# A change to a kernel

A Trainium2 kernel in raw Bass. Each change is traced through the code before it is run; then its result is given, and at the end why.

## The inputs

From the reference program:

~~~python
D_MODEL = 2048
BATCH = 1
SEQ = 256
DEPTH = 1
N_META = 16
D_MIX = D_MODEL
D_SC = D_MIX // 2
D_CF = D_MIX - D_SC
SC_WIDTH = 3
CF_WIDTH = 31
D_IN = 3 * D_SC + 2 * D_CF
D_FF = 5632
FFN_RES_SCALE = 0.5
EPS = 1e-6
kernel_name = "hymba_parallel_shortconv_conformer_macaron"
_drawn_inputs = setup_inputs
def setup_inputs(seed: int = 0) -> dict:
    key = jax.random.key(seed)
    ks = jax.random.split(key, 24)
    f32 = jnp.float32
    nrm = lambda k, shape, scale: (jax.random.normal(k, shape, f32) * scale).astype(f32)
    gain = lambda k, shape: 1.0 + 0.05 * jax.random.normal(k, shape, f32)
    L = DEPTH
    return {
        "x": jax.random.normal(ks[0], (BATCH, SEQ, D_MODEL), f32),
        "meta_tokens": nrm(ks[1], (N_META, D_MODEL), 1.0),
        "ffn1_norm": gain(ks[2], (L, D_MODEL)),
        "ffn1_w_gate": nrm(ks[3], (L, D_MODEL, D_FF), D_MODEL ** -0.5),
        "ffn1_w_up": nrm(ks[4], (L, D_MODEL, D_FF), D_MODEL ** -0.5),
        "ffn1_w_down": nrm(ks[5], (L, D_FF, D_MODEL), D_FF ** -0.5),
        "mix_norm": gain(ks[6], (L, D_MODEL)),
        "w_in": nrm(ks[7], (L, D_MODEL, D_IN), D_MODEL ** -0.5),
        "b_in": nrm(ks[8], (L, D_IN), 0.02),
        "conv_sc_w": nrm(ks[9], (L, SC_WIDTH, D_SC), SC_WIDTH ** -0.5),
        "conv_cf_w": nrm(ks[10], (L, CF_WIDTH, D_CF), CF_WIDTH ** -0.5),
        "conv_cf_b": nrm(ks[11], (L, D_CF), 0.02),
        "ln_cf_g": gain(ks[12], (L, D_CF)),
        "ln_cf_b": nrm(ks[13], (L, D_CF), 0.02),
        "w_out": nrm(ks[14], (L, D_MIX, D_MODEL), D_MIX ** -0.5),
        "ffn2_norm": gain(ks[15], (L, D_MODEL)),
        "ffn2_w_gate": nrm(ks[16], (L, D_MODEL, D_FF), D_MODEL ** -0.5),
        "ffn2_w_up": nrm(ks[17], (L, D_MODEL, D_FF), D_MODEL ** -0.5),
        "ffn2_w_down": nrm(ks[18], (L, D_FF, D_MODEL), D_FF ** -0.5),
        "final_norm": gain(ks[19], (D_MODEL,)),
    }
def setup_inputs(seed=0):
    import zlib
    import numpy as np
    out = dict(_drawn_inputs(seed))
    spreads = {}
    factors = {'b_in': 2.828, 'conv_cf_b': 4.561, 'ln_cf_g': 2.959, 'ln_cf_b': 8.0, 'ffn2_norm': 3.503}
    for name, (base, spread) in spreads.items():
        noise = np.random.default_rng([zlib.crc32(name.encode()), seed]).standard_normal(out[name].shape)
        drawn = base * np.exp(spread * noise) if base else spread * noise
        out[name] = __import__('jax').numpy.asarray(drawn.astype(out[name].dtype))
    for name, factor in factors.items():
        out[name] = (out[name] * factor).astype(out[name].dtype)
    return out
~~~

## The kernel

This version passes the check below. Parts that the changes do not touch are left out, as marked.

~~~python
from contextlib import ExitStack
import concourse.bass as bass
from concourse import mybir
ALU = mybir.AluOpType
ACT = mybir.ActivationFunctionType
F32 = mybir.dt.float32
F32R = mybir.dt.float32r
P = 128
EPS = 1e-6
BLOCK = 1024
RING = 4
BANK = 512
SET = 4
def build(nc, x, meta_tokens, ffn1_norm, ffn1_w_gate, ffn1_w_up, ffn1_w_down, mix_norm, w_in, b_in,
          conv_sc_w, conv_cf_w, conv_cf_b, ln_cf_g, ln_cf_b, w_out,
          ffn2_norm, ffn2_w_gate, ffn2_w_up, ffn2_w_down, final_norm, out):
    D = x.shape[2]
    SEQ = x.shape[1]
    META = meta_tokens.shape[0]
    T = META + SEQ
    FF = ffn1_w_gate.shape[2]
    KD = D // P
    KF = FF // P
    DS = conv_sc_w.shape[2]
    KS = DS // P
    SCW = conv_sc_w.shape[1]
    CFW = conv_cf_w.shape[1]
    PAD = CFW - 1 - META
    HALVES = SEQ // P
    ALL = slice(0, T)
    KEPT = slice(META, T)
    G_FF = KF // 2
    G_D = KD // SET
    G_MIX = KS // 2
    G_B = KS // SET
    N_GU = 2 * KD // 4
    N_DOWN = KF // 2
    N_B = KD // 2
    N_OUT = KS // 2
# ... lines 40 to 49 left out
    before = {b[0]: a[0] for a, b in zip(sizes, sizes[1:])}
    with ExitStack() as ctx:
        def sb(name, shape, dt=F32):
            return ctx.enter_context(nc.sbuf_tensor(name, shape, dt))
        def sem(name):
            return ctx.enter_context(nc.semaphore(name))
        ps = ctx.enter_context(nc.psum_tensor("ps", [P, 2 * SET, BANK], F32))
        ROW_BLOCK, BUFFER = T, 4 * T
        sb("to_rows", [P, (192 - nc.sbuf_base) % 256 // 32 * 8])
        x_at = nc.sbuf_base
        sb("x_region", [P, 2 * KD * T])
        a_at = nc.sbuf_base
        sb("a_region", [P, 2 * KF * T])
        gain1 = sb("gain1", [P, KD])
        raw = [sb(f"raw{i}", [P, BLOCK]) for i in range(RING)]
        w_at = nc.sbuf_base
        sb("w_region", [P, 2 * RING * BUFFER])
        assert w_at % 256 == 0 and x_at % 256 == a_at % 256 == 192 and 4 * BUFFER % 256 == 0
        sq = sb("sq", [P, 2, T])
        step = sb("step", [P, 2, T])
        sq_sum = step[:, 0, :]
        rstd = sb("rstd", [P, T])
        tok = sb("tok", [P, 4, HALVES])
        tok_sums = sb("tok_sums", [P, HALVES, G_D])
        t12 = sb("t12", [P, 4, T])
        t1, t2 = t12[:, 0:2, :], t12[:, 2:4, :]
        res = sb("res", [P, KD, T])
        par = sb("par", [P, 4, P])
        ident = sb("ident", [P, P])
        ones = sb("ones", [P, P])
        x_sums, meta_sum = tok[:, 0:3, :].rearrange("p s h -> p h s"), tok[:, 3, 0:1]
        def at(name, offset, shape, dt=F32):
            return nc.alloc_sbuf_tensor_at(name, shape, dt, offset=offset)
        x_hi = at("x_hi", x_at, [P, KD, T], F32R)
        x_lo = at("x_lo", x_at + 4 * KD * T, [P, KD, T], F32R)
        x2_hi = at("x2_hi", x_at + 0, [P, KD, SEQ], F32R)
        x2_lo = at("x2_lo", x_at + 0 + 4 * KD * SEQ, [P, KD, SEQ], F32R)
        def weights(name, rows, pitch, shift):
            n = BLOCK // rows
            lead = shift(0) % 32 // 4
            both = [[at(f"{name}_{part}{s}", w_at + 4 * (BUFFER * (RING * b + s) - lead) + shift(s),
                        [P, rows, pitch], F32R)[:, :, lead:lead + n] for s in range(RING)]
                    for b, part in enumerate(("hi", "lo"))]
            assert all(shift(s) + 4 * ((rows - 1) * pitch + n) <= 4 * BUFFER for s in range(RING))
            return both
        NEAR = SEQ + -(-(SCW - 1) // 4) * 4
        w_rows = weights("w_rows", 4, ROW_BLOCK, lambda s: 0)
# ... lines 97 to 109 left out
        def block_weights(phase, g, i):
            s = slot(phase, g, i)
            if phase in ("gu1", "ag"):
                both = w_rows if isinstance(g, int) and g == 0 else w_class[i // 2]
            elif phase == "down1":
                a, b = down_rows[i]
                both = w_same[a % 4] if b == a + 4 else w_next[a % 4]
            elif phase == "b":
                both = w_kept[b_rows[i][0] % 4]
            else:
                both = w_class[0] if phase in ("cv", "gu2") else w_same[0]
            return both[0][s], both[1][s]
        def raw_rows(phase, s):
            return raw[s][:, :].rearrange("p (c n) -> p c n", c=4 if phase in ("gu1", "ag", "cv", "gu2") else 2)
# ... lines 124 to 144 left out
        ln_sum = at("ln_sum", ln_at, [P, SEQ])
# ... lines 146 to 148 left out
        PRODUCTS = 6
# ... lines 150 to 160 left out
        def param(name, i):
            if name == "ffn1":
                return gain1[:, i:i + 1]
            return par[:, 0, row0[name] + i:row0[name] + i + 1]
        def bias_in(i):
            return par[:, 1, i:i + 1]
        def cf_tap(k, c):
            row = k * KS + c
            return par[:, 2 + row // P, row % P:row % P + 1]
        raw_loaded = [sem(f"raw_loaded{i}") for i in range(RING)]
        hi_ready = sem("hi_ready")
        lo_ready = sem("lo_ready")
        block_used = sem("block_used")
        emptied = sem("emptied")
        gain_loaded, gain_turned, gain_ready = sem("gain_loaded"), sem("gain_turned"), sem("gain_ready")
        par_loaded, x_loaded = sem("par_loaded"), [sem(f"x_loaded{i}") for i in range(4)]
        meta_loaded, meta_turned, meta_ready = sem("meta_loaded"), sem("meta_turned"), sem("meta_ready")
        first_hi, first_lo, x_squared = sem("first_hi"), sem("first_lo"), sem("x_squared")
        first_loaded = [sem("first_loaded0"), sem("first_loaded1")]
        ones_set, ident_zero, ident_set = sem("ones_set"), sem("ident_zero"), sem("ident_set")
        par_turned, par_ready, x_turned = sem("par_turned"), sem("par_ready"), sem("x_turned")
        gain_of = {"start": "ffn1", "down1": "mix", "out_cf": "ffn2"}
        xhi_ready, xlo_ready, sq_ready, sum_ready, stats_done, var_ready, sd_ready, newton = (
            {n: sem(f"{what}_{n}") for n in gain_of}
            for what in ("xhi_ready", "xlo_ready", "sq_ready", "sum_ready", "stats_done", "var_ready",
                         "sd_ready", "newton"))
        silu_ready, prod_ready, ahi_ready, alo_ready = (
            {n: sem(f"{what}_{n}") for n in ("gu1", "gu2")}
            for what in ("silu_ready", "prod_ready", "ahi_ready", "alo_ready"))
        pad_set, sig_ready, z_ready = sem("pad_set"), sem("sig_ready"), sem("z_ready")
        c_ready, cv_ready, sc_step = sem("c_ready"), sem("cv_ready"), sem("sc_step")
        cf_step, ln_added = sem("cf_step"), sem("ln_added")
        cf_first, cf_second, cf_product = sem("cf_first"), sem("cf_second"), sem("cf_product")
        sc_first = sem("sc_first")
# ... lines 195 to 199 left out
        ysc_ready, ysc_hi, ysc_lo = sem("ysc_ready"), sem("ysc_hi"), sem("ysc_lo")
        ln_mean_done, ln_mu_set, centred = sem("ln_mean_done"), sem("ln_mu_set"), sem("centred")
        ln_sq, ln_var_sum, ln_var_done = sem("ln_sq"), sem("ln_var_sum"), sem("ln_var_done")
        ln_folded, gain_halved = sem("ln_folded"), sem("gain_halved")
        ln_var, ln_sd, ln_newton, normed = sem("ln_var"), sem("ln_sd"), sem("ln_newton"), sem("normed")
# ... lines 205 to 209 left out
        def before_block(phase, g, i):
            return block0[phase] + i + n_blocks[phase] * g
        def slot(phase, g, i):
            return (n_blocks[phase] * g + i) % RING if isinstance(g, int) else i % RING
        def turn(phase, g, i):
            if isinstance(g, int):
                return (block0[phase] + n_blocks[phase] * g + i) // RING
            return (block0[phase] + i) // RING + n_blocks[phase] // RING * g
        def banks_before(phase, g):
            return KD + SET * group0[phase] + SET * g
        def previous(phase, g):
            if not isinstance(g, int) or g > 0:
                return phase, g - 1
            return (before[phase], n_groups[before[phase]] - 1) if phase in before else ("", 0)
        def over_all_but_two(engine, phase, body):
            n = n_groups[phase]
            body(0, 0)
            body(1, 1)
            if n > SET:
                with engine.Fori(2, n, 2) as g:
                    body(g, 0)
                    body(g + 1, 1)
            else:
                for g in range(2, n):
                    body(g, g % 2)
        def over_groups(engine, phase, body):
            n = n_groups[phase]
            body(0, 0)
            if n > SET:
                with engine.Fori(1, n - 1, 2) as g:
                    body(g, 1)
                    body(g + 1, 0)
            else:
                for g in range(1, n - 1):
                    body(g, g % 2)
            if n > 1:
                body(n - 1, 1)
        width = {"gu1": T, "down1": T, "ag": T, "cv": NEAR, "b": SEQ, "out_sc": SEQ, "out_cf": SEQ,
                 "gu2": SEQ, "down2": SEQ}
        def tokens(phase):
            return slice(T - width[phase], T)
        STEPS = CFW - 1
# ... lines 252 to 260 left out
        def steps_after(phase, b):
            if phase not in spread or b >= len(spread[phase]):
                return []
            q = first_step[phase] + sum(spread[phase][:b])
            return [(*divmod(i, STEPS), i) for i in range(q, min(q + spread[phase][b], STEPS * KS // 2))]
        out_pieces = [slice(g * BANK, (g + 1) * BANK) for g in range(G_D)]
        wide_pieces = [slice(g * 2 * BANK, (g + 1) * 2 * BANK) for g in range(G_D // 2)]
        HALF_BLOCK = slice(0, 2), slice(2, 4)
# ... lines 269 to 271 left out
            def load_meta():
                for h in range(HALVES):
                    meta_half = meta_tokens[:, h * (D // 2):(h + 1) * (D // 2)]
                    sp.dma_start(m_rows[:, h, :],
                                 meta_half.rearrange("t (c p) -> c t p", p=P)).then_inc(meta_loaded, 16)
            def load_x(i):
                cols = slice(i * (D // 4), (i + 1) * (D // 4))
                sp.dma_start(x_tok[:, :, cols],
                             x[0, :, cols].rearrange("(h p) d -> p h d", p=P)).then_inc(x_loaded[i], 16)
            def load_first(src):
                dst = raw[0][:, :].rearrange("p (c n) -> p c n", c=4)
                for half in range(2):
                    sp.dma_start(dst[:, 2 * half:2 * half + 2, :],
                                 src[:, 2 * half:2 * half + 2, :]).then_inc(first_loaded[half], 16)
                    if half == 0:
                        load_meta()
            def load(phase, g, i, src, n):
                ahead, s = before_block(phase, g, i), slot(phase, g, i)
                if not isinstance(ahead, int) or ahead >= RING:
                    sp.wait_ge(lo_ready, ahead - (RING - 1))
                sp.dma_start(raw[s][:, :].rearrange("p (c n) -> p c n", n=n), src).then_inc(raw_loaded[s], 16)
            def paired(phase, wa, wb, col_a, col_b):
                rows = [w.rearrange("(q c p) n -> q p c n", c=4, p=P) for w in (wa, wb)]
                every_fourth = [w.rearrange("(c q p) n -> q p c n", q=4, p=P) for w in (wa, wb)]
                def body(g, parity):
                    for i in range(n_blocks[phase]):
                        if phase == "gu1" and isinstance(g, int) and g == 0:
                            for q in {0: (0,), 2: (1,), 4: (2, 3)}.get(i, ()):
                                load_x(q)
                        apart = phase in ("gu1", "ag") and not (isinstance(g, int) and g == 0)
                        src = (every_fourth if apart else rows)[i % 2][
                            i // 2, :, :, bass.ds(g * 256 + (col_a, col_b)[i % 2], 256)]
                        if phase == "gu1" and isinstance(g, int) and g == 0 and i == 0:
                            load_first(src)
                        else:
                            load(phase, g, i, src, 256)
                over_groups(sp, phase, body)
            def single(phase, w, first_row):
                rows = w.rearrange("(k c p) n -> k p c n", c=2, p=P)
                def body(g, parity):
                    for i in range(n_blocks[phase]):
                        load(phase, g, i, rows[first_row // (2 * P) + i, :, :, bass.ds(g * 512, 512)], 512)
                        if phase == "down2" and g == 0 and i == RING:
                            sp.wait_ge(block_used, block0["down2"])
                            sp.dma_start(gain_tok[:, :], final_norm.unsqueeze(0).broadcast_to([P, D])
                                         ).then_inc(gain_spread, 16)
                over_groups(sp, phase, body)
            def pairs(phase, w, row_pairs):
                rows = w.rearrange("(k p) n -> p k n", p=P)
                for g in range(n_groups[phase]):
                    for i, (a, b) in enumerate(row_pairs):
                        load(phase, g, i, rows[:, a:b + 1:b - a, bass.ds(g * 512, 512)], 512)
# ... lines 324 to 360 left out
        def _(pe):
            def turn_pair(q):
                if q % 2 == 0:
                    pe.wait_ge(x_loaded[q // 2], 16)
                if q >= 3:
                    pe.wait_ge(emptied, 2 * (q - 2))
                for c in (2 * q, 2 * q + 1):
                    for h in range(HALVES):
                        at_col = c % 2 * SEQ + h * P
                        m = pe.transpose(ps[:, 4 + q % 3, at_col:at_col + P], x_tok[:, h, c * P:(c + 1) * P],
                                         ident[:, :])
                m.then_inc(x_turned, 2)
            def start_between(i):
                if i in (0, 1, 3):
                    for q in {0: (2, 3), 1: (4, 5), 3: (6, 7)}[i]:
                        turn_pair(q)
                if i == 5:
                    pe.wait_ge(par_loaded, 16 * (len(rows0) + 4))
                    pe.wait_ge(emptied, KD)
                    for s in range(4):
                        pe.transpose(ps[:, 4, s * P:s * P + n_rows[s]], par_rows[0:n_rows[s], s, :],
                                     ident[0:n_rows[s], 0:n_rows[s]]).then_inc(par_turned, 1)
            pe.wait_ge(ones_set, 1)
            def keep_warm(n):
                for _ in range(n):
                    pe.matmul(ps[:, 0, 0:P], ones[:, :], ones[:, :], start=True, stop=True)
            keep_warm(7)
            pe.wait_ge(ident_set, 1)
            pe.wait_ge(gain_loaded, 16)
            pe.transpose(ps[:, 3, 0:KD], gain_rows[:, :], ident[0:KD, 0:KD]).then_inc(gain_turned, 1)
            keep_warm(3)
            turn_pair(0)
            pe.wait_ge(meta_loaded, 16 * HALVES)
            for h in range(HALVES):
                m = pe.transpose(ps[:, 7, h * P:(h + 1) * P], m_rows[:, h, :], ident[:, :])
            m.then_inc(meta_turned, 1)
            turn_pair(1)
            keep_warm(4)
            def product(bank, n, w_high, w_low, act_high, act_low, first, last):
                dst = ps[:, bank, 0:n]
                pe.matmul(dst, w_high, act_high, start=first, stop=False)
                pe.matmul(dst, w_high, act_low, start=False, stop=False)
                return pe.matmul(dst, w_low, act_high, start=False, stop=last)
            def start_group(phase, g):
                if phase != "gu1" or not isinstance(g, int) or g > 0:
                    pe.wait_ge(emptied, banks_before(phase, g) - SET)
            def start_block(phase, g, i):
                pe.wait_ge(lo_ready, before_block(phase, g, i) + 1)
            def square_sums(norm, phase):
                pe.wait_ge(sum_ready[norm], 5 if norm == "start" else KD)
                pe.matmul(ps[:, 7, 0:width[phase]], ones[:, :], sq_sum[:, tokens(phase)],
                          start=True, stop=True).then_inc(stats_done[norm], 1)
                pe.wait_ge(stats_done[norm], 1)
            def paired(phase, norm):
                toks = tokens(phase)
                def body(g, parity):
                    first_group = isinstance(g, int) and g == 0
                    start_group(phase, g)
                    if norm and isinstance(g, int) and g == 1:
                        pe.wait_ge(var_ready[norm], 1)
                        if norm == "start":
                            pe.wait_ge(par_ready, 4)
                    for i in range(n_blocks[phase]):
                        s = slot(phase, g, i)
                        opening = norm == "start" and first_group
                        if opening and i == 0:
                            pe.wait_ge(first_lo, 1)
                        else:
                            start_block(phase, g, i)
                        w_hi, w_lo = block_weights(phase, g, i)
                        for j, c in ([(j, c) for j in range(2) for c in range(4)] if phase in ("cv", "gu2")
                                     else [(j, c) for c in range(4) for j in range(2)]):
                                k = i // 2 + 4 * c if phase in ("gu1", "ag") and not first_group else 4 * (i // 2) + c
                                if norm and first_group and i % 2 == 0 and j == 0:
                                    pe.wait_ge(xlo_ready[norm], k + 1)
                                if opening and i == 0 and c == 2 and j == 0:
                                    start_block(phase, g, i)
                                cols = slice(j * P, (j + 1) * P)
                                bank = SET * parity + 2 * (i % 2) + j
                                moving = ((x2_hi[:, k, :], x2_lo[:, k, :]) if phase == "gu2"
                                          else (x_hi[:, k, toks], x_lo[:, k, toks]))
                                m = product(bank, width[phase], w_hi[:, c, cols], w_lo[:, c, cols],
                                            *moving, k == 0, k == KD - 1)
                        m.then_inc(block_used, 1)
                        if norm and first_group and i == (6 if norm == "start" else 3):
                            square_sums(norm, phase)
                        if norm == "start" and first_group:
                            start_between(i)
                over_groups(pe, phase, body)
# ... lines 450 to 482 left out
            def last_group(g):
# ... lines 484 to 487 left out
                def half_block(i, h):
                        s = slot("down2", g, i)
                        toks = slice(h * P, (h + 1) * P)
                        dst = ps[:, HALVES * g + h, :]
                        for c in range(2):
                            k = 2 * i + c
                            w_high, w_low = (w[:, c, :] for w in block_weights("down2", g, i))
                            a_hi, a_lo = a_of["gu2"]
                            pe.matmul(dst, a_hi[:, k, toks], w_high, start=k == 0, stop=False)
                            pe.matmul(dst, a_lo[:, k, toks], w_high, start=False, stop=False)
                            m = pe.matmul(dst, a_hi[:, k, toks], w_low, start=False, stop=k == KF - 1)
                        return m
                split = N_DOWN - RING if g == G_D - 1 else N_DOWN
                for i in range(split):
# ... lines 502 to 507 left out
                    if i == N_DOWN // 2 and g < G_D - 1:
                        if g == 0:
                            pe.wait_ge(emptied, banks_before("down2", 0))
                        for h in range(HALVES):
                            for j in range(SET):
                                m = pe.transpose(ps[:, HALVES * (g + 1) + h, j * P:(j + 1) * P],
                                                 res[:, SET * g + j, META + h * P:META + (h + 1) * P], ident[:, :])
                            m.then_inc(res_turned, 1)
                    if i == N_DOWN // 2 and g == G_D - 1:
                        pe.wait_ge(ident_doubled, 1)
                        for h in range(HALVES):
                            for j in range(SET):
                                pe.matmul(ps[:, HALVES * g + h, j * P:(j + 1) * P],
                                          res[:, SET * g + j, META + h * P:META + (h + 1) * P], ident[:, :],
                                          start=False, stop=False)
                if split < N_DOWN:
                    for h in range(HALVES):
                        for i in range(split, N_DOWN):
                            if h == 0:
                                start_block("down2", g, i)
                            m = half_block(i, h)
                        m.then_inc(tile_done, 1)
            def layernorm_sums(b):
                if b == 6:
                    pe.wait_ge(ln_added, KS)
                    pe.wait_ge(emptied, banks_before("out_sc", 1))
                    pe.matmul(ps[:, 0, SEQ:2 * SEQ], ones[:, :], ln_sum[:, :],
                              start=True, stop=True).then_inc(ln_mean_done, 1)
                    pe.wait_ge(ln_mean_done, 1)
                if b == 10:
                    pe.wait_ge(ln_var_sum, 1)
                    pe.wait_ge(emptied, banks_before("out_sc", 2))
                    pe.matmul(ps[:, SET, SEQ:2 * SEQ], ones[:, :], ln_sum[:, :],
                              start=True, stop=True).then_inc(ln_var_done, 1)
                    pe.wait_ge(ln_var_done, 1)
                if b == 7:
                    pe.wait_ge(ln_mu_set, 1)
                if b == 11:
                    pe.wait_ge(ln_var, 1)
            paired("gu1", "start")
            for g in range(G_D):
                pairs_group("down1", g, down_rows, a1_hi, a1_lo)
            paired("ag", "down1")
            paired("cv", None)
            for g in range(G_B):
                pairs_group("b", g, b_rows, x_hi, x_lo)
            pe.wait_ge(block_used, block0["out_sc"])
            for g in range(G_D):
                single_group("out_sc", g, g % 2, y_hi, y_lo, 0, slice(0, SEQ), KS,
                             ysc_lo, lambda i: i + 1, layernorm_sums)
            for g in range(G_D):
                single_group("out_cf", g, g % 2, y_hi, y_lo, KS, slice(0, SEQ), KS,
                             ycf_lo, lambda i: i // 2 + 1)
            paired("gu2", "out_cf")
# ... lines 562 to 564 left out
        def _(act):
            act.dma_start(gain_rows[0:KD, :], ffn1_norm[0].rearrange("(r p) -> r p", p=P)).then_inc(gain_loaded, 16)
            def high(phase, g, i):
                s = slot(phase, g, i)
                act.wait_ge(raw_loaded[s], 16 * turn(phase, g, i) + (16 if s else 0))
                ahead = before_block(phase, g, i)
                if not isinstance(ahead, int) or ahead >= RING:
                    act.wait_ge(block_used, ahead - (RING - 1))
                act.activation(block_weights(phase, g, i)[0], raw_rows(phase, s), ACT.Copy).then_inc(hi_ready, 1)
            def operand(phase, norm, t):
                toks = tokens(phase)
                act.wait_ge(emptied, 2 * (t // 2) + 2 if norm == "start" else banks_before(norm, 0) + t + 1)
                dst = x2_hi[:, t, :] if phase == "gu2" else x_hi[:, t, toks]
                act.activation(dst, res[:, t, toks], ACT.Copy,
                               scale=param(gain_of[norm], t)).then_inc(xhi_ready[norm], 1)
            def square(phase, norm, t):
                toks = tokens(phase)
                if t >= 2:
                    act.wait_ge(sum_ready[norm], t - 1)
                act.activation(sq[:, t % 2, toks], res[:, t, toks], ACT.Square).then_inc(sq_ready[norm], 1)
            def token_squares(g, h):
                if g < G_D - 1:
                    act.wait_ge(res_added, HALVES * g + h + 1)
                    act.activation(sq_tok[:, h, :], o_tok[:, h, out_pieces[g]], ACT.Square,
                                   accum_out=tok_sums[:, h, g:g + 1]).then_inc(sums_set, 1)
                else:
                    act.activation(sq_tok[:, h, :], ps[:, HALVES * g + h, :], ACT.Square, scale=0.5,
                                   accum_out=tok_sums[:, h, g:g + 1]).then_inc(sums_set, 1)
            def residual(b):
                g, i = divmod(b, N_DOWN)
                if i == N_DOWN // 2 + RING and g < G_D - 1:
                    for h in range(HALVES):
                        act.wait_ge(res_turned, HALVES * g + h + 1)
                        act.activation(o_tok[:, h, out_pieces[g]], ps[:, HALVES * (g + 1) + h, :],
                                       ACT.Copy).then_inc(res_copied, 1)
            def root(norm, phase):
                act.wait_ge(var_ready[norm], 1)
                act.activation(step[:, 1, tokens(phase)], step[:, 0, tokens(phase)],
                               ACT.Sqrt).then_inc(sd_ready[norm], 1)
            def finish(now, phase, g, at_step):
# ... lines 605 to 625 left out
                if phase == "ag" and at_step == 0:
                    act.wait_ge(emptied, read + 4)
                    for j in range(2):
                        act.activation(t2[:, j, :], t2[:, j, :], ACT.Sigmoid,
                                       bias=bias_in(4 * KS + 2 * g + j)).then_inc(sig_ready, 1)
                if phase == "cv" and at_step == 0:
                    act.wait_ge(emptied, read + 2)
                    for j in range(2):
                        act.activation(t1[:, j, 0:NEAR], t1[:, j, 0:NEAR], ACT.Identity,
                                       bias=bias_in(KS + 2 * g + j)).then_inc(c_ready, 1)
                if phase == "cv" and at_step == 1:
                    for c in (2 * g, 2 * g + 1):
# ... lines 638 to 666 left out
            def layernorm(b):
                if b == 10:
                    act.wait_ge(centred, 1)
                    act.wait_ge(ysc_lo, KS // 2)
                    act.activation(y_f[:, :, :], zc[:, :, :], ACT.Square).then_inc(ln_sq, 1)
                if b == 13:
                    act.wait_ge(ln_var, 1)
                    act.activation(step[:, 1, 0:SEQ], step[:, 0, 0:SEQ], ACT.Sqrt).then_inc(ln_sd, 1)
                if b in (16, 18):
                    n = (b - 16) // 2
                    half = slice(SET * n, SET * (n + 1))
                    act.wait_ge(normed, n + 1)
                    for c in range(half.start, half.stop):
                        act.activation(y_f[:, c, :], zc[:, c, :], ACT.Silu, scale=param("ln_g", c),
                                       bias=param("ln_b", c)).then_inc(ycf_ready, 1)
                    act.wait_ge(ycf_ready, half.stop)
                    act.activation(y_hi[:, KS + half.start:KS + half.stop, :], y_f[:, half, :],
                                   ACT.Copy).then_inc(ycf_hi, 1)
            def square_x(h, half):
                act.wait_ge(x_loaded[2 * half + 1], 16)
                act.activation(t12[:, :, :].rearrange("p a t -> p (a t)")[:, 0:D // 2],
                               x_tok[:, h, half * (D // 2):(half + 1) * (D // 2)], ACT.Square,
                               accum_out=x_sums[:, h, half:half + 1]).then_inc(x_squared, 1)
            act.wait_ge(gain_turned, 1)
            act.activation(gain1[:, :], ps[:, 3, 0:KD], ACT.Copy).then_inc(gain_ready, 1)
            act.wait_ge(gain_ready, 1)
            act.wait_ge(first_loaded[0], 16)
# ... lines 694 to 730 left out
            def phase_blocks(phase, norm=None, between=None):
                def body(g, parity):
                    for i in range(n_blocks[phase]):
                        if not (phase == "gu1" and isinstance(g, int) and g == 0):
                            high(phase, g, i)
                        if i in (3, 4, 5):
                            finish(phase, *previous(phase, g), i - 3)
                        if norm and isinstance(g, int) and g == 1 and i == 1:
                            root(norm, phase)
                        if phase in spread:
                            conv_products(phase, n_blocks[phase] * g + i)
                        if between:
                            between(n_blocks[phase] * g + i)
                over_all_but_two(act, phase, body)
# ... lines 745 to 767 left out
        def _(dve):
            dve.memset(ones[:, :], 1.0).then_inc(ones_set, 1)
            def low(phase, g, i):
                s = slot(phase, g, i)
                dve.wait_ge(hi_ready, before_block(phase, g, i) + 1)
                w_hi, w_lo = block_weights(phase, g, i)
                dve.tensor_tensor(w_lo, raw_rows(phase, s), w_hi.bitcast(F32),
                                  ALU.subtract).then_inc(lo_ready, 1)
            def operand(phase, norm, t):
                toks = tokens(phase)
                dve.wait_ge(xhi_ready[norm], t + 1)
                high, low_part = ((x2_hi[:, t, :], x2_lo[:, t, :]) if phase == "gu2"
                                  else (x_hi[:, t, toks], x_lo[:, t, toks]))
                dve.scalar_tensor_tensor(low_part, res[:, t, toks], param(gain_of[norm], t),
                                         high.bitcast(F32), ALU.mult,
                                         ALU.subtract).then_inc(xlo_ready[norm], 1)
            def add_square(phase, norm, t):
                toks = tokens(phase)
                dve.wait_ge(sq_ready[norm], t + 1)
                if t == 0:
                    dve.tensor_copy(sq_sum[:, toks], sq[:, 0, toks]).then_inc(sum_ready[norm], 1)
                else:
                    dve.wait_ge(sum_ready[norm], t)
                    dve.tensor_tensor(sq_sum[:, toks], sq_sum[:, toks], sq[:, t % 2, toks],
                                      ALU.add).then_inc(sum_ready[norm], 1)
            def inverse(sd, y, sd_done, steps):
                dve.wait_ge(sd_done, 1)
                dve.reciprocal(y, sd).then_inc(steps, 1)
            def inverse_root(dst, var, sd, y, q, sd_done, steps):
                inverse(sd, y, sd_done, steps)
                newton_step(dst, var, y, q, steps)
            def newton_step(dst, var, y, q, steps):
                dve.wait_ge(steps, 1)
                dve.tensor_tensor(q, var, y, ALU.mult).then_inc(steps, 1)
                dve.wait_ge(steps, 2)
                dve.tensor_tensor(q, q, y, ALU.mult).then_inc(steps, 1)
                dve.wait_ge(steps, 3)
                dve.tensor_scalar(q, q, -0.5, 1.5, ALU.mult, ALU.add).then_inc(steps, 1)
                dve.wait_ge(steps, 4)
                dve.tensor_tensor(dst, q, y, ALU.mult).then_inc(steps, 1)
                dve.wait_ge(steps, 5)
            def over_two(row, w, n=2):
                return row.unsqueeze(1).broadcast_to([P, n, w])
            def finish(phase, g, at_step):
                if not phase:
# ... lines 813 to 825 left out
                if phase in ("gu1", "gu2"):
# ... lines 827 to 831 left out
                    if at_step == 2:
                        dve.wait_ge(ahi_ready[phase], g + 1)
                        pair = bass.ds(2 * g, 2)
                        dve.tensor_tensor(a_of[phase][1][:, pair, 0:w], t2[:, :, 0:w], a_of[phase][0][:, pair, 0:w].bitcast(F32),
                                          ALU.subtract).then_inc(alo_ready[phase], 1)
                if phase == "ag" and at_step == 1:
                    dve.wait_ge(emptied, read + 4)
# ... lines 839 to 860 left out
                if phase == "b" and at_step == 0:
# ... lines 862 to 870 left out
                    for c in range(SET * g, SET * (g + 1), 2):
                        dve.wait_ge(ysc_hi, c // 2 + 1)
                        dve.tensor_tensor(y_lo[:, c:c + 2, :], y_f[:, c:c + 2, :], y_hi[:, c:c + 2, :].bitcast(F32),
                                          ALU.subtract).then_inc(ysc_lo, 1)
                if phase in ("down1", "out_sc", "out_cf"):
                    if at_step == 0:
# ... lines 877 to 900 left out
            def token_gain(g, h):
                if g == 0 and h == 0:
                    dve.wait_ge(gain_spread, 16)
                    dve.tensor_scalar(gain_tok[:, out_pieces[-1]], gain_tok[:, out_pieces[-1]], 0.5, None,
                                      ALU.mult).then_inc(gain_halved, 1)
                dve.wait_ge(sums_set, HALVES * g + h + 1)
                cols = slice(BANK * g, BANK * (g + 1))
                dve.tensor_tensor(o_tok[:, h, cols], o_tok[:, h, cols], gain_tok[:, cols],
                                  ALU.mult).then_inc(tok_read, 1)
            def conv_adds(phase, b):
                for pair, n, q in steps_after(phase, b):
# ... lines 912 to 915 left out
                    if n < STEPS - 1:
# ... lines 917 to 919 left out
                        if n >= 2:
                            dve.wait_ge(cf_step, q - 1)
                        dve.tensor_tensor(dst, dst, tap_product[:, q % PRODUCTS, :, :],
                                          ALU.add).then_inc(cf_step, 1)
                    else:
                        dve.wait_ge(cf_step, q)
                        dve.tensor_tensor(zc[:, tiles, :], zc[:, tiles, :], zd[:, :, :],
                                          ALU.add).then_inc(cf_step, 1)
                        dve.wait_ge(cf_step, q + 1)
                        for c in (2 * pair, 2 * pair + 1):
                            if c == 0:
                                dve.tensor_copy(ln_sum[:, :], zc[:, 0, :]).then_inc(ln_added, 1)
                            else:
                                dve.wait_ge(ln_added, c)
                                dve.tensor_tensor(ln_sum[:, :], ln_sum[:, :], zc[:, c, :],
                                                  ALU.add).then_inc(ln_added, 1)
            def layernorm(b):
                if b == 8:
                    dve.wait_ge(ln_mean_done, 1)
                    dve.tensor_scalar(ln_mu[:, :], ps[:, 0, SEQ:2 * SEQ], 1.0 / DS, None,
                                      ALU.mult).then_inc(ln_mu_set, 1)
                    dve.wait_ge(ln_mu_set, 1)
                    dve.tensor_tensor(zc[:, :, :], zc[:, :, :], over_two(ln_mu[:, :], SEQ, KS),
                                      ALU.subtract).then_inc(centred, 1)
                if b == 10:
                    dve.wait_ge(ln_sq, 1)
                    dve.tensor_tensor(y_f[:, 0:4, :], y_f[:, 0:4, :], y_f[:, 4:8, :], ALU.add).then_inc(ln_folded, 1)
                    dve.wait_ge(ln_folded, 1)
                    dve.tensor_tensor(y_f[:, 0:2, :], y_f[:, 0:2, :], y_f[:, 2:4, :], ALU.add).then_inc(ln_folded, 1)
                    dve.wait_ge(ln_folded, 2)
                    dve.tensor_tensor(ln_sum[:, :], y_f[:, 0, :], y_f[:, 1, :], ALU.add).then_inc(ln_var_sum, 1)
                if b == 11:
                    dve.wait_ge(ln_var_done, 1)
                    dve.tensor_scalar(step[:, 0, 0:SEQ], ps[:, SET, SEQ:2 * SEQ], 1.0 / DS, EPS, ALU.mult,
                                      ALU.add).then_inc(ln_var, 1)
                if b == 13:
                    inverse(step[:, 1, 0:SEQ], ln_mu[:, :], ln_sd, ln_newton)
                if b == 16:
                    low_y(0)
                    norm_half(1)
            def layernorm_first(b):
                if b == 14:
                    newton_step(ln_rstd[:, :], step[:, 0, 0:SEQ], ln_mu[:, :], sq[:, 1, 0:SEQ], ln_newton)
                    norm_half(0)
                if b == 18:
                    low_y(1)
            def norm_half(n):
                half = slice(SET * n, SET * (n + 1))
                dve.tensor_tensor(zc[:, half, :], zc[:, half, :], over_two(ln_rstd[:, :], SEQ, SET),
                                  ALU.mult).then_inc(normed, 1)
            def low_y(n):
                half = slice(SET * n, SET * (n + 1))
                dve.wait_ge(ycf_hi, n + 1)
                dve.tensor_tensor(y_lo[:, KS + half.start:KS + half.stop, :], y_f[:, half, :],
                                  y_hi[:, KS + half.start:KS + half.stop, :].bitcast(F32),
                                  ALU.subtract).then_inc(ycf_lo, 1)
            def copy_pair(q):
                dve.wait_ge(x_turned, 2 * q + 2)
                dve.tensor_copy(res[:, 2 * q:2 * q + 2, META:T],
                                ps[:, 4 + q % 3, :].rearrange("p (c t) -> p c t", c=2)).then_inc(emptied, 2)
            copy_pair(0)
            dve.wait_ge(meta_turned, 1)
            dve.tensor_copy(res[:, :, 0:META],
                            ps[:, 7, 0:HALVES * P].rearrange("p (c t) -> p c t", t=META)).then_inc(meta_ready, 1)
            copy_pair(1)
            dve.wait_ge(first_hi, 1)
            dve.tensor_tensor(w_rows[1][0][:, HALF_BLOCK[0], :], raw_rows("gu1", 0)[:, HALF_BLOCK[0], :],
                              w_rows[0][0][:, HALF_BLOCK[0], :].bitcast(F32), ALU.subtract).then_inc(first_lo, 1)
            for t in (0, 1):
                operand("gu1", "start", t)
            dve.wait_ge(hi_ready, 1)
            dve.tensor_tensor(w_rows[1][0][:, HALF_BLOCK[1], :], raw_rows("gu1", 0)[:, HALF_BLOCK[1], :],
                              w_rows[0][0][:, HALF_BLOCK[1], :].bitcast(F32), ALU.subtract).then_inc(lo_ready, 1)
            for t in (2, 3):
                operand("gu1", "start", t)
# ... lines 995 to 1002 left out
            dve.wait_ge(ident_set, 1)
            dve.tensor_reduce(sq_sum[:, 0:META], ident[:, :].rearrange("p (c t) -> p t c", t=META),
                              mybir.AxisListType.X, ALU.add).then_inc(sum_ready["start"], 1)
            dve.wait_ge(x_squared, 1 + 2 * HALVES)
            dve.tensor_tensor(x_sums[:, :, 2], x_sums[:, :, 0], x_sums[:, :, 1],
                              ALU.add).then_inc(sum_ready["start"], 1)
            dve.wait_ge(sum_ready["start"], 2)
            dve.tensor_scalar(sq_sum[:, 0:META], sq_sum[:, 0:META], meta_sum, None,
                              ALU.mult).then_inc(sum_ready["start"], 1)
            for h in range(HALVES):
                dve.tensor_scalar(sq_sum[:, META + h * P:META + (h + 1) * P], ident[:, :], x_sums[:, h, 2:3], None,
                                  ALU.mult).then_inc(sum_ready["start"], 1)
            parity_of = [0]
            def phase_blocks(phase, norm=None, between=None, first=None):
                def body(g, parity):
                    parity_of[0] = 1 - parity
                    for i in range(n_blocks[phase]):
                        if not (phase == "gu1" and isinstance(g, int) and g == 0):
                            low(phase, g, i)
                        if first:
                            first(n_blocks[phase] * g + i)
                        at_step = i - 3 if phase == "out_sc" and g == G_D - 1 else i - 2
                        if at_step in (0, 1, 2):
                            finish(*previous(phase, g), at_step)
                        if norm and isinstance(g, int) and g == 0 and i == 7:
                            toks = tokens(phase)
                            dve.wait_ge(stats_done[norm], 1)
                            dve.tensor_scalar(step[:, 0, toks], ps[:, 7, 0:width[phase]], 1.0 / D, EPS,
                                              ALU.mult, ALU.add).then_inc(var_ready[norm], 1)
                        if norm and isinstance(g, int) and g == 1 and i == 1:
                            toks = tokens(phase)
                            inverse_root(rstd[:, toks], step[:, 0, toks], step[:, 1, toks], sq[:, 0, toks],
                                         sq[:, 1, toks], sd_ready[norm], newton[norm])
                        if between:
                            between(n_blocks[phase] * g + i)
                return body
            def run(phase, norm=None, between=None, first=None):
                over_all_but_two(dve, phase, phase_blocks(phase, norm, between, first))
            run("gu1", "start")
            run("down1")
            def ag_between(b):
                if b == 4:
                    dve.memset(z[:, :, 0:PAD], 0.0).then_inc(pad_set, 1)
                conv_adds("ag", b)
            def out_between(b):
                conv_adds("out_sc", b)
                layernorm(b)
# ... lines 1050 to 1086 left out
_INS = ["x", "meta_tokens", "ffn1_norm", "ffn1_w_gate", "ffn1_w_up", "ffn1_w_down", "mix_norm", "w_in",
        "b_in", "conv_sc_w", "conv_cf_w", "conv_cf_b", "ln_cf_g", "ln_cf_b", "w_out",
        "ffn2_norm", "ffn2_w_gate", "ffn2_w_up", "ffn2_w_down", "final_norm"]
def kernel(**inputs):
# ... lines 1091 to 1095 left out
    for name in _INS:
        a = np.ascontiguousarray(inputs[name])
        arrays[f"in_{name}"] = a
        args.append(nc.dram_tensor(f"in_{name}", a.shape, mybir.dt.from_np(a.dtype), kind="ExternalInput").ap())
    out = nc.dram_tensor("out_y", inputs["x"].shape, F32, kind="ExternalOutput").ap()
# ... lines 1101 to 1103 left out
~~~

## The check

Each version is built for the chip and then run in the instruction-level simulator with its race detector on. The run must end, and the outputs must be finite and agree with the reference within bounds. A version can fail by a data race, a semaphore race, a deadlock, NaN or inf, wrong values, a read of memory that it has not written, or a refusal by the build. The simulator fills memory that was never written with NaN and refuses most reads of bytes that still belong to an earlier tile. The race detector takes semaphore waits and drains, with what follows from them, as order. Queue order serves between TensorE's matmuls and transposes, except in the row-tile case below; on another engine it does not order a compute instruction's write after an earlier compute instruction's read, whatever the distance. It also counts as data races, when nothing orders them, two engines on one PSUM bank and 32-partition quadrant, reads included; two matmuls from different row tiles of one tiling mode into one bank and quadrant; and two Pool instructions in which different Q7 cores both read or both write the same 16 partitions, the cores being counted from each operand's start partition. A wait on an engine's compute instruction covers its earlier compute instructions. Most reads of SBUF or PSUM bytes last written under another tensor's name are refused, padding included.

## Change 1, to the kernel above

~~~diff
--- before.py
+++ after.py
@@ -65,6 +65,7 @@
         w_at = nc.sbuf_base
         sb("w_region", [P, 2 * RING * BUFFER])
         assert w_at % 256 == 0 and x_at % 256 == a_at % 256 == 192 and 4 * BUFFER % 256 == 0
+        sq_at = nc.sbuf_base
         sq = sb("sq", [P, 2, T])
         step = sb("step", [P, 2, T])
         sq_sum = step[:, 0, :]
@@ -76,10 +77,14 @@
         res = sb("res", [P, KD, T])
         par = sb("par", [P, 4, P])
         ident = sb("ident", [P, P])
+        ones_at = nc.sbuf_base
         ones = sb("ones", [P, P])
         x_sums, meta_sum = tok[:, 0:3, :].rearrange("p s h -> p h s"), tok[:, 3, 0:1]
         def at(name, offset, shape, dt=F32):
             return nc.alloc_sbuf_tensor_at(name, shape, dt, offset=offset)
+        sum_hi = at("sum_hi", sq_at, [P, T], F32R)
+        sum_lo = at("sum_lo", sq_at + 4 * T, [P, T], F32R)
+        ones_r = at("ones_r", ones_at, [P, P], F32R)
         x_hi = at("x_hi", x_at, [P, KD, T], F32R)
         x_lo = at("x_lo", x_at + 4 * KD * T, [P, KD, T], F32R)
         x2_hi = at("x2_hi", x_at + 0, [P, KD, SEQ], F32R)
@@ -177,8 +182,10 @@
         meta_loaded, meta_turned, meta_ready = sem("meta_loaded"), sem("meta_turned"), sem("meta_ready")
         first_hi, first_lo, x_squared = sem("first_hi"), sem("first_lo"), sem("x_squared")
         first_loaded = [sem("first_loaded0"), sem("first_loaded1")]
+        sum_high, sum_low = sem("sum_high"), sem("sum_low")
         ones_set, ident_zero, ident_set = sem("ones_set"), sem("ident_zero"), sem("ident_set")
         par_turned, par_ready, x_turned = sem("par_turned"), sem("par_ready"), sem("x_turned")
+        nth_sum = {"start": 1, "down1": 2, "ln_mean": 3, "ln_var": 4, "out_cf": 5}
         gain_of = {"start": "ffn1", "down1": "mix", "out_cf": "ffn2"}
         xhi_ready, xlo_ready, sq_ready, sum_ready, stats_done, var_ready, sd_ready, newton = (
             {n: sem(f"{what}_{n}") for n in gain_of}
@@ -406,11 +413,12 @@
                     pe.wait_ge(emptied, banks_before(phase, g) - SET)
             def start_block(phase, g, i):
                 pe.wait_ge(lo_ready, before_block(phase, g, i) + 1)
+            def sum_over_partitions(dst, toks):
+                pe.matmul(dst, ones_r[:, :], sum_hi[:, toks], start=True, stop=False)
+                return pe.matmul(dst, ones_r[:, :], sum_lo[:, toks], start=False, stop=True)
             def square_sums(norm, phase):
-                pe.wait_ge(sum_ready[norm], 5 if norm == "start" else KD)
-                pe.matmul(ps[:, 7, 0:width[phase]], ones[:, :], sq_sum[:, tokens(phase)],
-                          start=True, stop=True).then_inc(stats_done[norm], 1)
-                pe.wait_ge(stats_done[norm], 1)
+                pe.wait_ge(sum_low, nth_sum[norm])
+                sum_over_partitions(ps[:, 7, 0:width[phase]], tokens(phase)).then_inc(stats_done[norm], 1)
             def paired(phase, norm):
                 toks = tokens(phase)
                 def body(g, parity):
@@ -529,17 +537,13 @@
                         m.then_inc(tile_done, 1)
             def layernorm_sums(b):
                 if b == 6:
-                    pe.wait_ge(ln_added, KS)
+                    pe.wait_ge(sum_low, nth_sum["ln_mean"])
                     pe.wait_ge(emptied, banks_before("out_sc", 1))
-                    pe.matmul(ps[:, 0, SEQ:2 * SEQ], ones[:, :], ln_sum[:, :],
-                              start=True, stop=True).then_inc(ln_mean_done, 1)
-                    pe.wait_ge(ln_mean_done, 1)
+                    sum_over_partitions(ps[:, 0, SEQ:2 * SEQ], slice(0, SEQ)).then_inc(ln_mean_done, 1)
                 if b == 10:
-                    pe.wait_ge(ln_var_sum, 1)
+                    pe.wait_ge(sum_low, nth_sum["ln_var"])
                     pe.wait_ge(emptied, banks_before("out_sc", 2))
-                    pe.matmul(ps[:, SET, SEQ:2 * SEQ], ones[:, :], ln_sum[:, :],
-                              start=True, stop=True).then_inc(ln_var_done, 1)
-                    pe.wait_ge(ln_var_done, 1)
+                    sum_over_partitions(ps[:, SET, SEQ:2 * SEQ], slice(0, SEQ)).then_inc(ln_var_done, 1)
                 if b == 7:
                     pe.wait_ge(ln_mu_set, 1)
                 if b == 11:
@@ -781,6 +785,11 @@
                 dve.scalar_tensor_tensor(low_part, res[:, t, toks], param(gain_of[norm], t),
                                          high.bitcast(F32), ALU.mult,
                                          ALU.subtract).then_inc(xlo_ready[norm], 1)
+            def split_sum(total, toks, n):
+                dve.tensor_copy(sum_hi[:, toks], total).then_inc(sum_high, 1)
+                dve.wait_ge(sum_high, nth_sum[n])
+                dve.tensor_tensor(sum_lo[:, toks], total, sum_hi[:, toks].bitcast(F32),
+                                  ALU.subtract).then_inc(sum_low, 1)
             def add_square(phase, norm, t):
                 toks = tokens(phase)
                 dve.wait_ge(sq_ready[norm], t + 1)
@@ -790,6 +799,9 @@
                     dve.wait_ge(sum_ready[norm], t)
                     dve.tensor_tensor(sq_sum[:, toks], sq_sum[:, toks], sq[:, t % 2, toks],
                                       ALU.add).then_inc(sum_ready[norm], 1)
+                if t == KD - 1:
+                    dve.wait_ge(sum_ready[norm], KD)
+                    split_sum(sq_sum[:, toks], toks, norm)
             def inverse(sd, y, sd_done, steps):
                 dve.wait_ge(sd_done, 1)
                 dve.reciprocal(y, sd).then_inc(steps, 1)
@@ -933,6 +945,9 @@
                                 dve.wait_ge(ln_added, c)
                                 dve.tensor_tensor(ln_sum[:, :], ln_sum[:, :], zc[:, c, :],
                                                   ALU.add).then_inc(ln_added, 1)
+                            if c == KS - 1:
+                                dve.wait_ge(ln_added, KS)
+                                split_sum(ln_sum[:, :], slice(0, SEQ), "ln_mean")
             def layernorm(b):
                 if b == 8:
                     dve.wait_ge(ln_mean_done, 1)
@@ -948,6 +963,8 @@
                     dve.tensor_tensor(y_f[:, 0:2, :], y_f[:, 0:2, :], y_f[:, 2:4, :], ALU.add).then_inc(ln_folded, 1)
                     dve.wait_ge(ln_folded, 2)
                     dve.tensor_tensor(ln_sum[:, :], y_f[:, 0, :], y_f[:, 1, :], ALU.add).then_inc(ln_var_sum, 1)
+                    dve.wait_ge(ln_var_sum, 1)
+                    split_sum(ln_sum[:, :], slice(0, SEQ), "ln_var")
                 if b == 11:
                     dve.wait_ge(ln_var_done, 1)
                     dve.tensor_scalar(step[:, 0, 0:SEQ], ps[:, SET, SEQ:2 * SEQ], 1.0 / DS, EPS, ALU.mult,
@@ -1012,6 +1029,8 @@
             for h in range(HALVES):
                 dve.tensor_scalar(sq_sum[:, META + h * P:META + (h + 1) * P], ident[:, :], x_sums[:, h, 2:3], None,
                                   ALU.mult).then_inc(sum_ready["start"], 1)
+            dve.wait_ge(sum_ready["start"], 5)
+            split_sum(sq_sum[:, :], ALL, "start")
             parity_of = [0]
             def phase_blocks(phase, norm=None, between=None, first=None):
                 def body(g, parity):
~~~

### Trace

1. The diff, hunk by hunk.
   - `sq_at = nc.sbuf_base` is taken before `sq`.
   - `ones_at` is taken before `ones`. New names are `sum_hi` at `sq_at`, `sum_lo` at `sq_at + 4 * T`, and `ones_r` at `ones_at`, all F32R.
   - New semaphores `sum_high` and `sum_low`; table `nth_sum` with 1 to 5.
   - PE: `sum_over_partitions` makes two F32R matmuls. `square_sums` waits on `sum_low` and loses its `stats_done` wait; bank 7.
   - PE: `layernorm_sums` at b = 6 and 10 waits on `sum_low` and loses the trailing `ln_mean_done` and `ln_var_done` waits; banks 0 and 4.
   - DVE: `split_sum` writes `sum_hi`, then `sum_lo`. It is called at `t == KD - 1` in `add_square`, at `c == KS - 1` in `conv_adds`, at b = 10 in `layernorm`, and after the five "start" steps.

2. Addresses. `sq` is [P, 2, 272] fp32, 2176 bytes per partition. `sum_hi` covers bytes 0 to 1087, which is `sq[:, 0, :]`; `sum_lo` covers 1088 to 2175, which is `sq[:, 1, :]`. `ones_r` covers the 512 bytes of `ones`. These are views over allocated space, so SBUF does not grow. `x_at` is taken the same way before its `sb` call.

3. Does `split_sum` overwrite a square still being read? For "down1", KD = 16. At t = 15 the last add reads `sq[:, 1]`, then `dve.wait_ge(sum_ready[norm], KD)` waits for all 16. The add at t = 14, which reads `sq[:, 0]`, is covered too. ACT's square of t = 15 was waited for through `sq_ready`. Closed by that wait. At "start" the squares go to `t12`, not `sq`, in the printed `square_x`.

4. Does a later write to `sq` overtake the PE read? In `phase_blocks`, g = 0, i = 7, DVE executes `dve.wait_ge(stats_done[norm], 1)`. The increment sits on the second matmul, and a wait on an engine's compute instruction covers its earlier compute instructions. `inverse_root` uses `sq[:, 0]` and `sq[:, 1]` only in g = 1, later on DVE and after `sd_ready`. It writes them as `sq` before reading them as `sq`. `newton_step` ends with `dve.wait_ge(steps, 5)`, so the next split cannot overtake its reads.

5. LayerNorm reuse. `ln_sum` is summed with `ln_added` 1 to 8, then `dve.wait_ge(ln_added, KS)`, then the split. PE reads `sum_hi` and `sum_lo` at b = 6; DVE waits on `ln_mean_done` at b = 8, before the b = 10 split overwrites them. The b = 10 write to `ln_sum` follows the first split's reads, since `ln_mean_done` stands on `sum_low` at 3. For the variance, DVE waits on `ln_var_done` at b = 11 before `sq[:, 1, 0:SEQ]` serves as `q` at b = 14. Parts of `conv_adds` are left out, but the added lines are printed.

6. Semaphore counts. `sum_high` and `sum_low` each step by one, on DVE only: start 1, down1 2, ln_mean 3, ln_var 4, out_cf 5. Each split waits for its own `sum_high`, and PE waits for the matching `sum_low`. No second engine increments either. "start" reaches 1 during DVE setup, ahead of `run("gu1", "start")`; PE needs it after block i = 6. For the mean, PE waits at b = 6 of "out_sc", where it already waited for `ln_added` at 8, so no new cycle appears.

7. Removed waits. Does losing `pe.wait_ge(stats_done[norm], 1)` let PE touch bank 7 while DVE reads it? In g = 0, banks are `2 * (i % 2) + j`, 0 to 3; `turn_pair` uses 4 to 6, the parameter transpose 4. Group 1, banks 4 to 7, waits in `start_block` for `lo_ready` of its first block, which DVE raises only after its read of bank 7 at g = 0, i = 7. Bank 0's mean at b = 6 is read at b = 8 by DVE, and PE waits for `ln_mu_set` at b = 7 while its own blocks 4 to 7 use banks 4 to 7. The variance uses bank 4 while group 2 uses 0 to 3, and b = 11 waits for `ln_var`. No conflict in the printed lines.

8. Accumulation. The pair runs `start=True, stop=False`, then `start=False, stop=True` on one destination with no matmul between. As the Trainium skill's PSUM page states, `first_mm` clears the bits of the bank in the written quadrants and the next matmul adds. In bank 0 the earlier group's results were already released by the `emptied` wait. The result is hi plus lo, so values would hold.

9. Who writes the bytes of each new name? `sum_hi[:, toks]` is written by `dve.tensor_copy(sum_hi[:, toks], total)` and read by the subtraction through a bitcast and by PE. `sum_lo` is written by the subtraction. Token slices match: ALL for "start", `tokens(phase)` for the norms, `slice(0, SEQ)` for LayerNorm. These are sound.

10. The same question for `ones_r`. PE reads `ones_r[:, :]` in both matmuls of every partition sum. The only writer of those 512 bytes printed is `dve.memset(ones[:, :], 1.0).then_inc(ones_set, 1)`, under the name `ones`. No line added by the diff writes `ones_r`, and the name did not exist before, so unchanged left-out lines cannot write it. Does `pe.wait_ge(ones_set, 1)` help? It orders the memset before the read, so there is no race, but it does not change the name under which the bytes were written.

11. The check refuses most reads of bytes last written under another tensor's name. The contrast with the weights is clear: `w_rows` and the other overlays are written by ACT and DVE under the same view that PE reads. `ones_r` alone is read without a write of its own. The first such read is in `square_sums("start", "gu1")` after block i = 6 of group 0, on every schedule. Values would have been right, since 1.0 is the same word.

12. Weighing. Ordering, banks, counts and capacity close. The certain fault is the `ones_r` read, met at the first sum over partitions. A build refusal of an F32R matmul operand whose producer wrote plain F32 is a lesser possibility; the Trainium skill does not say. The forecast is a refused read of bytes that belong to another tensor's name.

Verdict before the run: it reads memory that it has not written, or goes out of bounds (chance of passing: 6 in 100).

### Result

The version read memory that it had not written, or went out of bounds.

~~~text
RuntimeError: Attempt to read data for sbuf tensor ones_r_51 (id: 27) accessed memory that's potentially conflicting with
  - ones (line 53, 
~~~

## Trying a fix

Steps 10 and 11 found this fault. The message, cut inside its parenthesis, names `ones_r_51` as the tensor read and `ones`, made at line 53, as the conflicting one. A repair must make the bytes that PE reads come from a rounded F32R write under the same name.

~~~diff
--- before.py
+++ after.py
@@ -78,6 +78,5 @@
         par = sb("par", [P, 4, P])
         ident = sb("ident", [P, P])
-        ones_at = nc.sbuf_base
-        ones = sb("ones", [P, P])
+        ones = sb("ones", [P, P], F32R)
         x_sums, meta_sum = tok[:, 0:3, :].rearrange("p s h -> p h s"), tok[:, 3, 0:1]
         def at(name, offset, shape, dt=F32):
@@ -85,5 +84,4 @@
         sum_hi = at("sum_hi", sq_at, [P, T], F32R)
         sum_lo = at("sum_lo", sq_at + 4 * T, [P, T], F32R)
-        ones_r = at("ones_r", ones_at, [P, P], F32R)
         x_hi = at("x_hi", x_at, [P, KD, T], F32R)
         x_lo = at("x_lo", x_at + 4 * KD * T, [P, KD, T], F32R)
@@ -183,5 +181,5 @@
         first_hi, first_lo, x_squared = sem("first_hi"), sem("first_lo"), sem("x_squared")
         first_loaded = [sem("first_loaded0"), sem("first_loaded1")]
-        sum_high, sum_low = sem("sum_high"), sem("sum_low")
+        sum_high, sum_low, ones_filled = sem("sum_high"), sem("sum_low"), sem("ones_filled")
         ones_set, ident_zero, ident_set = sem("ones_set"), sem("ident_zero"), sem("ident_set")
         par_turned, par_ready, x_turned = sem("par_turned"), sem("par_ready"), sem("x_turned")
@@ -391,5 +389,6 @@
             def keep_warm(n):
                 for _ in range(n):
-                    pe.matmul(ps[:, 0, 0:P], ones[:, :], ones[:, :], start=True, stop=True)
+                    pe.matmul(ps[:, 0, 0:P], ones[:, :].bitcast(F32), ones[:, :].bitcast(F32),
+                              start=True, stop=True)
             keep_warm(7)
             pe.wait_ge(ident_set, 1)
@@ -415,6 +414,6 @@
                 pe.wait_ge(lo_ready, before_block(phase, g, i) + 1)
             def sum_over_partitions(dst, toks):
-                pe.matmul(dst, ones_r[:, :], sum_hi[:, toks], start=True, stop=False)
-                return pe.matmul(dst, ones_r[:, :], sum_lo[:, toks], start=False, stop=True)
+                pe.matmul(dst, ones[:, :], sum_hi[:, toks], start=True, stop=False)
+                return pe.matmul(dst, ones[:, :], sum_lo[:, toks], start=False, stop=True)
             def square_sums(norm, phase):
                 pe.wait_ge(sum_low, nth_sum[norm])
@@ -771,5 +770,7 @@
         @block.vector
         def _(dve):
-            dve.memset(ones[:, :], 1.0).then_inc(ones_set, 1)
+            dve.memset(rstd[:, 0:P], 1.0).then_inc(ones_filled, 1)
+            dve.wait_ge(ones_filled, 1)
+            dve.tensor_copy(ones[:, :], rstd[:, 0:P]).then_inc(ones_set, 1)
             def low(phase, g, i):
                 s = slot(phase, g, i)
~~~

`ones` is now the F32R tensor itself, filled by a copy from idle `rstd`, so every read keeps the writer's name and the F32R operand has an F32R producer. `ones_set` still counts to 1, and no SBUF is added. `rstd` is next written in group 1, after waits that stand on `ones_set`. The risks are a left-out line that uses `ones` as F32 or `rstd` early, and a fault later in the run that the first one hid. A pass is likely. Chance of passing: 80 in 100.

The patched version passed the check.

The run confirms that one name for writer and reader satisfies the check; the patched version was not run on a chip. It removes the mismatch of names and gives up the second view of `ones`, at the price of one more DVE write and one more wait. PE still reads the same 1.0 values after `ones_set`, so the patch answers the check and is not shown to mend anything that a chip would meet. The cause's "a rounded F32R write" asks too much: the message concerns the name, and no run tested the `rstd` copy or the `bitcast(F32)` alone. That left-out lines bear the new dtype and the use of `rstd` was a guess.

## Why change 1 failed

The rule comes from the check: "Most reads of SBUF or PSUM bytes last written under another tensor's name are refused". The printed part of the message names no instruction, so it is likely, not shown, that the first sum in `square_sums` is the read refused.

In the kernel before the change, `square_sums` read `ones[:, :]`, the name that the memset wrote.

By the code, a chip would likely not be harmed: the bytes hold fp32 1.0, and `pe.wait_ge(ones_set, 1)` orders the memset before the read. Only the checker objects; not run.

The trace in hindsight. The forecast was right, and steps 10 and 11 decided it. Step 7's banks for the LayerNorm groups rest on `single_group`, which is left out, and step 5 touches the partly printed `conv_adds`. The patched version also leaves out the removed PE waits and keeps the `sum_hi` and `sum_lo` views over `sq` and the two-matmul sums, so the check finds no fault in them; this settles the doubts closed in steps 3 to 9 for the simulator only. The lesser possibility in step 12, a build refusal of an F32R operand whose producer wrote plain F32, did not occur: each version is built before it is run, and the message is a refused read.

To carry over. When a change adds a second name over existing bytes, whatever its dtype, check that the last write of the bytes before each read was made under the name that is read. For most reads, a last write under the other name does not satisfy this check, even with the bits right and the order waited for.
